# A change to a kernel

A Trainium2 kernel in raw Bass. Each change is traced through the code before it is run; then its result is given, and at the end why.

## The inputs

From the reference program:

~~~python
D_MODEL = 1024
BATCH = 1
SEQ = 512
DEPTH = 1
DEC_BATCH = 8
DEC_SEQ = 1
PAST_LEN = 4096
PAGE_SIZE = 128
D_A = D_MODEL
D_B = D_MODEL
D_C = D_MODEL
K_A = 3
K_B = 31
CHUNK = 128
C_GROUPS = 8
C_HEAD = D_C // C_GROUPS
N_BRANCH = 3
SPLIT_WIDTHS = (D_A, D_A, D_A, D_B, D_B, D_C, D_C, N_BRANCH * D_MODEL)
D_IN_TOTAL = 3 * D_A + 2 * D_B + 2 * D_C + N_BRANCH * D_MODEL
N_EXPERTS = 16
N_EXPERT_GROUPS = 4
EXPERTS_PER_GROUP = N_EXPERTS // N_EXPERT_GROUPS
TOP_K = 2
D_EXPERT = D_MODEL // 2
ALPHA = (2 * DEPTH) ** 0.25
BETA = (8 * DEPTH) ** -0.25
LN_EPS = 1e-5
kernel_name = 'parallel_conv_chunkmlp_moe_decode_step'
_drawn_inputs = setup_inputs
def setup_inputs(seed: int = 0) -> dict:
    key = jax.random.key(seed)
    ks = iter(jax.random.split(key, 40))
    f32 = jnp.float32
    def nrm(shape, scale):
        return jax.random.normal(next(ks), shape, f32) * scale
    return {
        'x_prompt': nrm((BATCH, SEQ, D_MODEL), 1.0),
        'x_sample': nrm((DEC_BATCH, DEC_SEQ, D_MODEL), 1.0),
        'state_conv_a': nrm((DEPTH, DEC_BATCH, K_A - 1, D_A), 1.0),
        'state_conv_b': nrm((DEPTH, DEC_BATCH, K_B - 1, D_B), 1.0),
        'w_in': nrm((DEPTH, D_MODEL, D_IN_TOTAL), D_MODEL ** -0.5),
        'conv_a_w': nrm((DEPTH, K_A, D_A), K_A ** -0.5),
        'w_a_out': nrm((DEPTH, D_A, D_MODEL), BETA * D_A ** -0.5),
        'conv_b_w': nrm((DEPTH, K_B, D_B), K_B ** -0.5),
        'conv_b_bias': nrm((DEPTH, D_B), 0.02),
        'norm_b_g': 1.0 + nrm((DEPTH, D_B), 0.1),
        'norm_b_b': nrm((DEPTH, D_B), 0.02),
        'w_b_out': nrm((DEPTH, D_B, D_MODEL), BETA * D_B ** -0.5),
        'v_norm_g': 1.0 + nrm((DEPTH, D_C), 0.1),
        'v_norm_b': nrm((DEPTH, D_C), 0.02),
        'w_spatial': nrm((DEPTH, C_GROUPS, CHUNK, CHUNK), CHUNK ** -0.5),
        'b_spatial': 1.0 + nrm((DEPTH, C_GROUPS, CHUNK), 0.1),
        'w_c_out': nrm((DEPTH, D_C, D_MODEL), BETA * D_C ** -0.5),
        'w_o': nrm((DEPTH, D_MODEL, D_MODEL), BETA * D_MODEL ** -0.5),
        'ln1_g': 1.0 + nrm((DEPTH, D_MODEL), 0.1),
        'ln1_b': nrm((DEPTH, D_MODEL), 0.02),
        'router_w': nrm((D_MODEL, N_EXPERTS), D_MODEL ** -0.5),
        'router_b': nrm((N_EXPERTS,), 0.01),
        'expert_w_gate': nrm((DEPTH, N_EXPERTS, D_MODEL, D_EXPERT), D_MODEL ** -0.5),
        'expert_w_up': nrm((DEPTH, N_EXPERTS, D_MODEL, D_EXPERT), D_MODEL ** -0.5),
        'expert_w_down': nrm((DEPTH, N_EXPERTS, D_EXPERT, D_MODEL), BETA * D_EXPERT ** -0.5),
        'ln2_g': 1.0 + nrm((DEPTH, D_MODEL), 0.1),
        'ln2_b': nrm((DEPTH, D_MODEL), 0.02),
    }
def setup_inputs(seed=0):
    import zlib
    import numpy as np
    out = dict(_drawn_inputs(seed))
    spreads = {}
    factors = {'norm_b_b': 8.0, 'v_norm_b': 2.778, 'ln2_b': 2.816, 'conv_b_bias': 3.829}
    for name, (base, spread) in spreads.items():
        noise = np.random.default_rng([zlib.crc32(name.encode()), seed]).standard_normal(out[name].shape)
        drawn = base * np.exp(spread * noise) if base else spread * noise
        out[name] = __import__('jax').numpy.asarray(drawn.astype(out[name].dtype))
    for name, factor in factors.items():
        out[name] = (out[name] * factor).astype(out[name].dtype)
    return out
~~~

## The kernel

This version passes the check below. Parts that the changes do not touch are left out, as marked.

~~~python
from contextlib import ExitStack, nullcontext
import concourse.bass as bass
from concourse import mybir
F32 = mybir.dt.float32
F32R = mybir.dt.float32r
BF16 = mybir.dt.bfloat16
I32 = mybir.dt.int32
ALU = mybir.AluOpType
ACT = mybir.ActivationFunctionType
AX = mybir.AxisListType
P = 128
D = 1024
KB = D // P
TP, TS = 512, 8
T = TP + TS
HALF = T // 2
NTB = 5
KA, KC = 3, 31
E, EF = 16, 512
# ... lines 20 to 25 left out
C = 96
PASSES = -(-T // C)
TURN = [PER_GROUP * (t % GROUPS) + t // GROUPS for t in range(E)]
EARLY = E - GROUPS
ALPHA = 2.0 ** 0.25
EPS = 1e-5
# ... lines 32 to 37 stand in the diff
N_GC = N_U + KB
N_GB = N_GC + 2 * KB
# ... lines 40 to 47 stand in the diff
DONE = {name: i + 1 for i, (name, _) in enumerate(ROUNDS)}
TILE = dict(ROUNDS)
BEFORE = {name: next((n for n, t in reversed(ROUNDS[:i]) if t == tile), None) for i, (name, tile) in enumerate(ROUNDS)}
class Tally:
    def __init__(self, eng, sem, start=0):
        self.eng, self.sem, self.base, self.n, self.var = eng, sem, start, 0, None
    def inc(self, ins):
        ins.then_inc(self.sem, 1)
        self.n += 1
    def value(self, lag=0):
        now = self.base + self.n - lag
        return now if self.var is None else self.var + now
    def wait(self, lag=0):
        self.eng.wait_ge(self.sem, self.value(lag))
    def enter(self, i, per):
        self.outer, self.per, self.var, self.n0 = self.n, per, i * per, self.n
    def leave(self, count):
        assert self.n - self.n0 == self.per, (self.n - self.n0, self.per)
        self.var, self.n = None, self.n0 + self.per * count
def rep(ap, axis, n):
    v = ap.unsqueeze(axis)
    shape = list(v.shape)
    shape[axis] = n
    return v.to_broadcast(shape)
def build(nc, x_prompt, x_sample, state_conv_a, state_conv_b, w_in, conv_a_w, w_a_out, conv_b_w, conv_b_bias,
# ... lines 73 to 85 left out
    with ExitStack() as ctx:
# ... lines 87 to 96 left out
        def place(name, where, shape, dt=F32, plus=0):
            return nc.alloc_sbuf_tensor_at(name, shape, dt, offset=at[where] + plus)
        def sb(name, shape, dt=F32):
            size = 1
            for n in shape[1:]:
                size *= n
            region(name, size * (2 if dt == BF16 else 4))
            return place(name, name, shape, dt)
        def sem(name):
            return ctx.enter_context(nc.semaphore(name))
        p_hi, p_lo = place("p_hi", "P_HI", [P, KB, T], F32R), place("p_lo", "P_LO", [P, KB, T], F32R)
        q_hi, q_lo = place("q_hi", "Q_HI", [P, KB, T], F32R), place("q_lo", "Q_LO", [P, KB, T], F32R)
        x_hi, x_lo = place("x_hi", "X_HI", [P, KB, T], F32R), place("x_lo", "X_LO", [P, KB, T], F32R)
        cb = place("cb", "CB", [P, KB, T])
        v = place("v", "V", [P, KB, T])
        m = place("m", "M", [P, KB, T])
        sig_b = place("sig_b", "V", [P, KB, T])
        vt = place("vt", "Q_HI", [P, 4, D])
# ... lines 115 to 121 stand in the diff
        x_tok = place("x_tok", "V", [P, 4, D])
        rows = place("rows", "M", [NROWS, D])
        xs_tok = place("xs_tok", "M", [TS, D], plus=D * 4)
        sb_tok = place("sb_tok", "M", [120, 2, D], plus=2 * D * 4)
# ... lines 126 to 143 left out
        b_pad = sb("b_pad", [P, KC - 1 + T])
        a_pad = sb("a_pad", [P, KA - 1 + T])
        acc_b = sb("acc_b", [P, T])
        acc_a = sb("acc_a", [P, T])
        par = sb("par", [P, KB * NROWS])
        bs = sb("bs", [P, KB, P])
        w00 = sb("w00", [P, KB])
# ... lines 151 to 158 stand in the diff
        std = sb("std", [P, T])
        sums_b = acc_b
        sums = acc_a
        eps_t = sb("eps_t", [P, 2])
        rw = sb("rw", [P, KB, E])
# ... lines 164 to 175 left out
        s_agg = sb("s_agg", [P, 4])
        s_max, s_sum, s_w1, s_w2, s_ps, s_t = (sb(f"s{i}", [P, NTB]) for i in range(6))
# ... lines 178 to 191 stand in the diff
        share_hi = place("share_hi", "Q_HI", [C, 4 * P], F32R, plus=NTB * D * 4 + 4 * C * 4)
        share_lo = place("share_lo", "Q_HI", [C, 4 * P], F32R, plus=NTB * D * 4 + 4 * C * 4 + 4 * P * 4)
        block_mean = place("block_mean", "acc_a", [P, P], plus=960)
        spread = place("spread", "acc_a", [TS, P], plus=960 + P * 4)
        y_out = place("y_out", "b_pad", [C, D], plus=6 * NTB * E * 4)
        u = place("u", "ws_t", [C, EF], plus=2016)
        u_hi = place("u_hi", "ev4", [P, FB, C], F32R, plus=C * 4)
        u_hi_last = place("u_hi_last", "ev0", [P, FB, C], F32R)
        u_lo_last = place("u_lo_last", "bs", [P, FB, C], F32R)
        u_lo = place("u_lo", "par", [P, FB, C], F32R)
        onehot = place("onehot", "acc_a", [P, NTB, C], BF16)
# ... lines 203 to 211 stand in the diff
        assert cursor[0] <= nc.sbuf_usable_end - 64, (cursor[0], nc.sbuf_usable_end)
        pr = [ctx.enter_context(nc.psum_tensor(f"pr{i}", [P, 2, 512], F32)) for i in range(2)]
        work = [ctx.enter_context(nc.psum_tensor(f"work{i}", [P, 2, 512], F32)) for i in range(2)]
        xs_in, rows_in, states_in, spatial_in, late_in = (sem(n) for n in ("xs_in", "rows_in", "states_in", "spatial_in", "late_in"))
        x_in = [sem(f"x_in{b}") for b in range(4)]
        const_ready, pool_chain = sem("const_ready"), sem("pool_chain")
        x_turned, x_rounded, x_split = sem("x_turned"), sem("x_rounded"), sem("x_split")
# ... lines 219 to 224 left out
        round_done = sem("round_done")
        dve_chain = sem("dve_chain")
        setup_done = sem("setup_done")
        summed = sem("summed")
        x_mean_ready, z_ready, sq_ready, zg_ready = (sem(n) for n in ("x_mean_ready", "z_ready", "sq_ready", "zg_ready"))
        wo_in = [sem(f"wo_in{j}") for j in range(4)]
        wo_centred, bias_ready, b_row_in = sem("wo_centred"), sem("bias_ready"), sem("b_row_in")
        tok_std = sem("tok_std")
        var_logits_mm = sem("var_logits_mm")
        centred = sem("centred")
        std_ready = sem("std_ready")
        std_used = sem("std_used")
        v_ready = sem("v_ready")
        tails_ready = sem("tails_ready")
        tails_out = sem("tails_out")
        vt_ready = sem("vt_ready")
        a_split, b_split, c_split, merged_split = sem("a_split"), sem("b_split"), sem("c_split"), sem("merged_split")
        conv_done = sem("conv_done")
# ... lines 243 to 264 left out
        class Pass:
            def __init__(self, tag):
# ... lines 267 to 270 left out
                self.hi = {k: sem(tag + f"{k}_hi") for k in MATRICES}
# ... lines 272 to 275 left out
                self.stored, self.half_stored, self.half_ready = sem(tag + "stored"), sem(tag + "half_stored"), sem(tag + "half_ready")
        first, further = Pass("first_"), Pass("more_")
# ... lines 278 to 285 stand in the diff
        def work_wait(eng, name):
            if BEFORE[name]:
                eng.wait_ge(*READ[BEFORE[name]])
# ... lines 289 to 308 left out
        def rounded(kind, i, last=False, opening=False, slots=None):
            return ring[:, RING_AT[slots or ("last" if last else kind + "0" if opening else kind)][i]]
        def before_chunk(ps, kind, i, t, last=False, second=False):
# ... lines 312 to 323 left out
        def _(sp):
            sp.dma_start(xs_tok[:], x_sample[:, 0, :]).then_inc(xs_in, 16)
            def load_x(b):
                sp.dma_start(x_tok[:, b, :], x_prompt[0, b * P:(b + 1) * P, :]).then_inc(x_in[b], 16)
# ... lines 328 to 349 left out
            def pairs(n0, gate, out_v):
                with sp.Fori(0, KB) as o:
                    load(0, o * 2 + n0, in_v, o * P + gate)
                    load(1, o * 2 + (n0 + 1), out_v, o * P)
            def singles(n0, view, col0):
                with sp.Fori(0, KB // 2) as i:
                    for s in range(2):
                        load(s, i * 2 + (n0 + s), view, i * 2 * P + (col0 + s * P))
            pairs(N_GA, G_A, a_out_v)
            singles(N_U, in_v, C_U)
            sp.dma_start(new_a_sample[0, :, 0:KA - 2, :], state_conv_a[0, :, 1:KA - 1, :]).then_inc(states_out, 16)
            sp.dma_start(new_b_sample[0, :, 0:KC - 2, :], state_conv_b[0, :, 1:KC - 1, :]).then_inc(states_out, 16)
# ... lines 362 to 380 left out
            def load_back():
                sp.dma_start(h_back[:, 0:4, :], h_rows[0:TP, :].rearrange("(b p) n -> p b n", p=P)).then_inc(back_in, 16)
                for i in range(2):
                    sp.dma_start(sh_back[:, i * (CS // 2):(i + 1) * (CS // 2)],
                                 h_rows[TP:T, :].rearrange("s (i c x) -> i s c x", i=2, x=CS // 2)[i]).then_inc(back_in, 16)
# ... lines 386 to 463 left out
        def _(pool):
            chain = Tally(pool, pool_chain)
# ... lines 466 to 492 left out
            pool.iota(c4[:].rearrange("p b (g i) -> p (b g) i", i=PER_GROUP), pattern=[[0, NTB * GROUPS], [-1, PER_GROUP]],
                      base=PER_GROUP, channel_multiplier=0, allow_small_or_imprecise_dtypes=True).then_inc(const_ready, 1)
# ... lines 495 to 504 left out
            pool.iota(iota, pattern=[[1, C]], base=1, channel_multiplier=0,
                      allow_small_or_imprecise_dtypes=True).then_inc(const_ready, 1)
# ... lines 507 to 531 left out
            chain.wait()
            chain.inc(pool.affine_select(out=spread[:], in_=spread[:], compare_op=ALU.is_ge, fill=0.0, base=0,
                                         pattern=[[1, P]], channel_multiplier=-rows_of))
            chain.wait()
# ... lines 536 to 538 left out
            chain.wait()
            chain.inc(pool.affine_select(out=block_mean[:].rearrange("p (s c) -> p s c", c=rows_of), in_=block_mean[:].rearrange("p (s c) -> p s c", c=rows_of),
                                         compare_op=ALU.is_ge, fill=0.0, base=0, pattern=[[-rows_of, TS], [0, rows_of]], channel_multiplier=1))
            chain.wait()
            pool.affine_select(out=block_mean[:].rearrange("p (s c) -> p s c", c=rows_of), in_=block_mean[:].rearrange("p (s c) -> p s c", c=rows_of),
                               compare_op=ALU.is_ge, fill=0.0, base=rows_of - 1, pattern=[[rows_of, TS], [0, rows_of]],
                               channel_multiplier=-1).then_inc(const_ready, 1)
# ... lines 546 to 581 left out
        def _(act):
            act.sem_inc(evacuated, 2)
            def round_w(slot, use, n):
                act.wait_ge(raw_in[slot], use * 16 + 16)
                act.wait_ge(proj_done, n + 1)
                for h in range(2):
                    k = slice(h * KB // 2, (h + 1) * KB // 2)
                    act.activation(w_hi[:, slot, k], raw[:, slot, k], ACT.Copy).then_inc(w_rounded, 1)
            def evacuate(n, src, out, func=ACT.Copy):
                act.wait_ge(proj_done, n + 3)
                act.activation(out, src[:, :, 0:HALF], func).then_inc(evacuated, 1)
            def halves(ap):
                return ap.rearrange("p (h t) -> p h t", h=2)
            act.wait_ge(x_turned, 1)
            act.activation(x_hi[:, :, TP:T], pr[1][:, 0, 0:KB * TS].rearrange("p (k s) -> p k s", s=TS), ACT.Copy).then_inc(x_rounded, 1)
            for b in range(4):
                if b == 3:
# ... lines 599 to 606 stand in the diff
                if r == 1:
                    act.dma_start(ws_nat[:], w_spatial[0].rearrange("g t s -> t g s")).then_inc(spatial_in, 16)
                if r == 2:
# ... lines 610 to 613 left out
                if r == 4:
                    act.dma_start(rw[:], router_w.rearrange("(k p) e -> p k e", p=P)).then_inc(late_in, 16)
                if r == 5:
                    act.dma_start(rb[:], router_b.partition_broadcast(P)).then_inc(late_in, 16)
            def column_block(j, with_loads=False):
                for r, (out, func, g) in enumerate(((halves(ev[0][:]), ACT.Sigmoid, 1), (halves(ev[1][:]), ACT.Copy, 1),
                                                    (None, ACT.Copy, 0), (halves(ev[2][:]), ACT.Copy, 2),
                                                    (halves(ev[3][:]), ACT.Copy, 2), (halves(ev[4][:]), ACT.Copy, 3))):
                    n = j * 6 + r
                    next_w(r % 2, j * 3 + r // 2, n)
# ... lines 624 to 629 stand in the diff
                    evacuate(n, pr[r % 2], out, func)
            column_block(0, with_loads=True)
            with act.Fori(1, KB) as j:
                column_block(j)
            def round_wo(i):
                act.wait_ge(proj_done, N_WO + i + 1)
                for h in range(2):
# ... lines 637 to 647 stand in the diff
                            n = i * 4 + (n0 + 2 * b + s)
                            if last and b and s:
                                round_wo(0)
                            else:
                                next_w(s, i * 2 + (n0 // 2 + b), n)
                            if s == 0:
                                act.wait_ge(gated, mm + 26)
                            evacuate(n, pr[s], halves(ev[2 * b + s][:]), ACT.Copy if s else ACT.Sigmoid)
# ... lines 656 to 661 stand in the diff
                        n = i * 2 + (n0 + s)
                        next_w(s, i + n0 // 2, n)
                        act.wait_ge(gated, i * 2 + (m0 + s + 26))
                        evacuate(n, pr[s], halves(ev[2 * s][:]))
            def root(name, k):
                act.wait_ge(round_done, DONE[name])
# ... lines 668 to 692 stand in the diff
            act.activation(agg[0:1, 0, 0:1], eps_t[0:1, 0:1], ACT.Sqrt)
            for i in range(KB):
# ... lines 695 to 699 left out
                act.activation(m[:, i, :], m[:, i, :], ACT.Copy, scale=par[:, i * NROWS + R_L1G:i * NROWS + R_L1G + 1]).then_inc(zg_ready, 1)
            def rounded_parts(ps, kind, s, use, t, free=(), last=False, chunks=range(CH), opening=False, second=False, slots=None):
                act.wait_ge(ps.landed[kind][s], use * 16 + 16)
                for i in chunks:
                    if i not in free:
                        act.wait_ge(*before_chunk(ps, "up" if slots == "up" else kind, i, t + (1 if slots == "up" else 0), last or slots == "down", second))
                    act.activation(rounded(kind, i, last, opening, slots), chunk(kind, s, i), ACT.Copy).then_inc(ps.hi[kind], 1)
# ... lines 707 to 715 left out
            act.activation(lg[0:E, :].rearrange("p (h t) -> p h t", h=2), pr[0][0:E, :, 0:HALF], ACT.Copy).then_inc(lg_ready, 1)
            act.wait_ge(logits_ready, 1)
            act.activation(probs[:], probs[:], ACT.Exp).then_inc(exp_ready, 1)
            def u_in_last(ps, t, part):
                act.wait_ge(ps.u_turned, t * 2 + 1 + part)
                act.activation(u_hi_last[:, part * FB // 2:(part + 1) * FB // 2].rearrange("p f t -> p (f t)"),
                               pr[1][:, 0, part * FB // 2 * C:(part + 1) * FB // 2 * C], ACT.Copy).then_inc(ps.u_hi_ready, 1)
            def tokens_in(ps, m, t):
                act.wait_ge(ps.turned, t + 2)
                act.activation(hs_hi[:, m % 2].rearrange("p (h k) t -> p h (k t)", h=2), work[0][:, :, 0:KB // 2 * C], ACT.Copy).then_inc(ps.hs_hi_ready, 1)
            def u_in(ps, t):
                act.wait_ge(ps.u_turned, t * 2 + 2)
                act.activation(u_hi[:].rearrange("p f t -> p (f t)"), pr[1][:, 0, 0:FB * C], ACT.Copy).then_inc(ps.u_hi_ready, 2)
            def rows_out(ps, t):
                act.wait_ge(ps.done["down"], t * CH + 2 * CH)
                act.wait_ge(ps.stored, t * 16 + 16)
                act.activation(y_out[:].rearrange("p (h n) -> p h n", h=2), work[1][0:C], ACT.Copy).then_inc(ps.y_ready, 1)
            def last_rows_out(ps, t, q, row0):
                x = E - 1
                for h in range(2):
                    cols = slice(h * D // 2, (h + 1) * D // 2)
                    act.wait_ge(ps.done["down"], t * CH + CH + 2 * (h + 1))
                    act.activation(y_last[:, cols], work[0][0:C, h, :], ACT.Copy).then_inc(ps.half_ready, 1)
                    if ps is first:
                        if h == 0:
                            act.wait_ge(end_mm, 2)
                            act.activation(share_hi[:], pr[1][0:C, 1, :], ACT.Copy).then_inc(end_act, 1)
                        act.activation(y_last_hi[:, cols], work[0][0:C, h, :], ACT.Copy).then_inc(end_act, 1)
                    act.wait_ge(ps.half_ready, q * 2 + (h + 1))
                    act.dma_start(y_rows[bass.ds(x * C + row0, C), cols], y_last[:, cols]).then_inc(ps.half_stored, 16)
# ... lines 746 to 809 left out
            def scaled(b):
                act.wait_ge(var_ready, (3, 5, 6)[b])
                act.activation(y_a[:, b, :], y_a[:, b, :], ACT.Copy, scale=agg[:, b % 2, 3:4]).then_inc(std2_ready, 1)
            def normalised():
# ... lines 814 to 816 left out
                act.activation(sz_in, sy_a, ACT.Copy).then_inc(end_act, 1)
# ... lines 818 to 820 left out
                act.activation(s_agg[:, 1:2], pr[0][:, 0, 2 * CS:2 * CS + 1], ACT.Copy, scale=-1.0).then_inc(end_act, 1)
# ... lines 822 to 844 left out
        def _(pe):
            pe.sem_inc(proj_done, 2)
            pe.wait_ge(const_ready, 1)
# ... lines 848 to 851 left out
            for b in range(4):
                pe.wait_ge(x_in[b], 16)
                if b == 1:
                    pe.wait_ge(x_split, 1)
# ... lines 856 to 858 left out
                if b == 3:
                    pe.wait_ge(x_split, 2)
                    for _ in range(10):
                        pe.transpose(pr[0][:, 0, 0:P], ident[:], ident[:])
            def setup_rows():
# ... lines 864 to 866 left out
                mm.then_inc(round_done, 1)
                pe.wait_ge(states_in, 16)
                for i in range(2):
                    work_wait(pe, f"sb{i}")
# ... lines 871 to 875 left out
                    mm.then_inc(round_done, 1)
            def setup_spatial():
                pe.wait_ge(const_ready, 3)
                pe.wait_ge(conv_done, KB)
                work_wait(pe, "ws0")
                for g in range(KB):
                    mm = pe.transpose(work[TILE["ws0"]][:, g // 4, g % 4 * P:(g % 4 + 1) * P], ws_nat[:, g, :], ident[:])
                mm.then_inc(round_done, 1)
            def project(slot, n, hi, lo, wait_free=True, ready=None):
                if wait_free:
                    pe.wait_ge(evacuated, n + 1)
                for k in range(KB):
                    if k % (KB // 2) == 0:
                        pe.wait_ge(w_split, n * 2 + (5 + k // (KB // 2)))
                    if ready is not None:
                        pe.wait_ge(ready, k + 1)
                    for w, x in ((w_hi, hi), (w_hi, lo), (w_lo, hi)):
                        for h in range(2):
                            mm = pe.matmul(pr[slot][:, h, 0:HALF], w[:, slot, k, :], x[:, k, h * HALF:(h + 1) * HALF],
                                           start=(k == 0 and w is w_hi and x is hi), stop=(k == KB - 1 and w is w_lo))
                mm.then_inc(proj_done, 1)
            def mean(name, z):
                work_wait(pe, name)
                for h in range(2):
                    mm = pe.matmul(work[TILE[name]][:, h, 0:HALF], mean_w[:], z[:, h * HALF:(h + 1) * HALF], start=True, stop=True)
                mm.then_inc(round_done, 1)
            def project_first():
                for h in range(2):
                    pe.wait_ge(x_split, 4 + h)
# ... lines 905 to 916 left out
            with pe.Fori(1, KB) as j:
                for r in range(6):
                    project(r % 2, j * 6 + r, x_hi, x_lo)
            def pairs(n0, count, hi, lo, ready):
                with pe.Fori(0, count) as o:
# ... lines 922 to 929 stand in the diff
            pe.wait_ge(const_ready, 2)
            pe.wait_ge(summed, 1)
            mean("meanV", sums)
            setup_spatial()
# ... lines 934 to 964 stand in the diff
                for i in range(2):
                    g = 2 * q + i
                    for c in range(4):
# ... lines 968 to 981 stand in the diff
                project(i % 2, N_WO + i, q_hi, q_lo, wait_free=i < 2, ready=None if i else merged_split)
            def logits(blocks):
                for k in blocks:
                    for h in range(2):
                        mm = pe.matmul(pr[0][0:E, h, 0:HALF], rw[:, k, :], m[:, k, h * HALF:(h + 1) * HALF],
                                       start=(k == 0), stop=(k == KB - 1))
                return mm
            def turn_rows(b):
                n = P if b < 4 else TS
                work_wait(pe, f"ht{b}")
                for k in range(KB):
                    mm = pe.transpose(work[TILE[f"ht{b}"]][0:n, k // 4, k % 4 * P:(k % 4 + 1) * P], m[:, k, b * P:b * P + n], ident[:])
                mm.then_inc(round_done, 1)
            pe.wait_ge(zg_ready, KB - 1)
            logits((0, 1))
            pe.wait_ge(summed, 5)
# ... lines 998 to 1018 left out
            pe.wait_ge(const_ready, 4)
            work_wait(pe, "pos")
# ... lines 1021 to 1026 left out
            mm.then_inc(round_done, 1)
# ... lines 1028 to 1046 left out
            def product(ps, kind, s, t, hi, lo, out, halves, last=False, chunks=range(CH), lo_waits=False, opening=False, slots=None):
# ... lines 1048 to 1112 left out
            def expert_pass(ps, n0):
# ... lines 1114 to 1152 left out
                if ps is first:
                    pe.wait_ge(const_ready, 6)
# ... lines 1155 to 1208 left out
        def _(dve):
            chain = Tally(dve, dve_chain)
            last = [chain]
            def do(ins, tally=chain):
                tally.inc(ins)
                last[0] = tally
            def settle():
                last[0].wait()
# ... lines 1217 to 1220 left out
            def to(s):
                return tallies[s]
            to_logits, to_mb, to_count, to_slots = (Tally(dve, s) for s in (logits_ready, mb_ready, count_ready, slots_ready))
            to_var, to_fin = (Tally(dve, s) for s in (var_ready, fin_ready))
            def col(k, r):
                return par[:, bass.ds(k * NROWS + r, 1)]
            def blk(t, k, a=0, b=T):
                return t[:, bass.ds(k, 1), a:b].rearrange("p o t -> p (o t)")
# ... lines 1229 to 1234 stand in the diff
            for b in range(4):
                dve.wait_ge(x_rounded, b + 2)
# ... lines 1237 to 1242 stand in the diff
                dve.wait_ge(round_done, DONE[f"sb{i}"])
                for q in range(2):
                    do(dve.tensor_copy(sb_t[:, 4 * i + 2 * q:4 * i + 2 * q + 2].rearrange("p k s c -> p (k s c)"),
                                       work[TILE[f"sb{i}"]][:, q, 0:480]), chain if q == 0 else to(setup_done))
            settle()
            par_k = par[:].rearrange("p (k r) -> p k r", r=NROWS)
# ... lines 1249 to 1258 left out
            def branches(j):
# ... lines 1260 to 1279 left out
                chain.wait(1)
                do(dve.tensor_tensor(blk(p_lo, j), acc_a[:], blk(p_hi, j).bitcast(F32), ALU.subtract), to(a_split))
                do(dve.tensor_scalar(conv_odd, b_pad[:, 1:1 + TP], col(j, R_CONVB + 1), None, ALU.mult))
                for k in range(2, KC - 1):
                    acc = conv_odd if k % 2 else conv_even
                    chain.wait(1)
                    do(dve.scalar_tensor_tensor(acc, b_pad[:, k:k + TP], col(j, R_CONVB + k), acc, ALU.mult, ALU.add))
                chain.wait(1)
# ... lines 1288 to 1301 left out
            def centre(name, z):
                dve.wait_ge(round_done, DONE[name])
# ... lines 1304 to 1317 left out
            def whiten(z, k):
                dve.wait_ge(std_ready, k)
                settle()
                do(dve.reciprocal(std[:], std[:]))
                settle()
                do(dve.tensor_tensor(z[:], z[:], rep(std[:], 1, KB), ALU.mult), to(std_used))
                settle()
            def affine(z, k, g, b, tally):
                do(dve.tensor_scalar(z[:, k, :], z[:, k, :], col(k, g), col(k, b), ALU.mult, ALU.add), tally)
            def merge(n0, o, b, how):
                dve.wait_ge(evacuated, o * 2 + (n0 + 1 + 3))
                gate, prod = ev[2 * b], ev[2 * b + 1]
                if how == "first":
                    do(dve.tensor_tensor(blk(m, o), gate[:], prod[:], ALU.mult), gates)
                    return
                do(dve.tensor_tensor(gate[:], gate[:], prod[:], ALU.mult))
                settle()
                do(dve.tensor_tensor(blk(m, o), blk(m, o), gate[:], ALU.add), gates)
                if how == "last":
                    settle()
                    split(blk(m, o), blk(q_hi, o), blk(q_lo, o), to(merged_split))
                    settle()
                    do(dve.scalar_tensor_tensor(blk(m, o), blk(x_hi, o).bitcast(F32), ALPHA, x_mean[:], ALU.mult, ALU.subtract))
                    settle()
                    do(dve.scalar_tensor_tensor(blk(m, o), blk(x_lo, o).bitcast(F32), ALPHA, blk(m, o), ALU.mult, ALU.add))
# ... lines 1343 to 1351 left out
            dve.wait_ge(round_done, DONE["ws0"])
            do(dve.tensor_copy(ws_t[:].rearrange("p (h g) t -> p h (g t)", h=2), work[TILE["ws0"]][:]), to(setup_done))
            squares(v, sq)
            sum_blocks(sq, sums, sq)
# ... lines 1356 to 1370 stand in the diff
                dve.wait_ge(round_done, DONE[f"sp{q}"])
                do(dve.tensor_tensor(v[:, 2 * q:2 * q + 2, 0:TP].rearrange("p g (c t) -> p g c t", c=4),
                                     work[TILE[f"sp{q}"]][:].rearrange("p g (c t) -> p g c t", c=4),
                                     rep(bs[:, 2 * q:2 * q + 2, :], 2, 4), ALU.add), to(spatial_read))
# ... lines 1375 to 1377 left out
            dve.wait_ge(tails_out, 80)
            for i in range(KB):
                dve.wait_ge(evacuated, N_U + i + 3)
# ... lines 1381 to 1400 left out
            def centre_weights(k):
                part, col_k = wo[k // 4][:, k % 4, :], w_mean[:, k:k + 1]
                do(dve.tensor_reduce(col_k, part, AX.X, ALU.add))
                settle()
                do(dve.tensor_scalar(col_k, col_k, 1.0 / D, None, ALU.mult))
# ... lines 1406 to 1415 stand in the diff
                if 3 <= o < 7:
                    dve.wait_ge(wo_in[o - 3], 32)
                    for k in (2 * o - 6, 2 * o - 5):
                        centre_weights(k)
            dve.wait_ge(round_done, DONE["biasL"])
            do(dve.scalar_tensor_tensor(b_logit[:], work[TILE["biasL"]][:, 0, 0:E], float(D), rb[:], ALU.mult, ALU.add), Tally(dve, bias_ready, 1))
# ... lines 1422 to 1438 left out
            def low_parts(ps, kind, s, t, chunks=range(CH), last=False, opening=False, slots=None):
                for i in chunks:
                    dve.wait_ge(ps.hi[kind], t * CH + (i + 1))
# ... lines 1442 to 1444 left out
            for b in range(NTB):
                n = P if b < 4 else TS
                dve.wait_ge(round_done, DONE[f"ht{b}"])
# ... lines 1448 to 1466 left out
            def behind(ins):
                chain.wait(1)
                do(ins())
            dve.wait_ge(const_ready, 4)
# ... lines 1471 to 1497 left out
            dve.wait_ge(round_done, DONE["pos"])
# ... lines 1499 to 1518 left out
            def take_ids(ps, m, t):
                dve.wait_ge(ps.ids_mm, t + 1)
                with nc.allow_low_precision(reason="whole numbers"):
                    dve.tensor_reduce(ids[:, m % 2:m % 2 + 1], pr[1][0:C, 1, 0:2], AX.X, ALU.add).then_inc(ps.ids_ready, 1)
            def tokens_low(ps, m, t):
                dve.wait_ge(ps.hs_hi_ready, t + 1)
                part = lambda x: x[:, m % 2].rearrange("p (h k) t -> p h (k t)", h=2)
                dve.tensor_tensor(part(hs_lo), work[0][:, :, 0:KB // 2 * C], part(hs_hi).bitcast(F32), ALU.subtract).then_inc(ps.hs_lo_ready, 1)
# ... lines 1527 to 1665 left out
            def partial(b, landed):
                dve.wait_ge(y_a_in[b], landed)
                to = y_a[:, b, :] if landed == 16 else z_tile[b][:].rearrange("p h t -> p (h t)")
# ... lines 1669 to 1781 left out
    for i, shape in enumerate(_OUTS):
# ... lines 1783 to 1786 left out
~~~

## The check

Each version is built for the chip and then run in the instruction-level simulator with its race detector on. The run must end, and the outputs must be finite and agree with the reference within bounds. A version can fail by a data race, a semaphore race, a deadlock, NaN or inf, wrong values, a read of memory that it has not written, or a refusal by the build. The simulator fills memory that was never written with NaN and refuses most reads of bytes that still belong to an earlier tile.

## Change 1, to the kernel above

~~~diff
--- before.py
+++ after.py
@@ -32,6 +32,7 @@
 A_BG, A_CG, A_H, B_VAL, B_GATE, C_U, C_V, G_A, G_B, G_C = (D * i for i in range(10))
 R_CONVB, R_CONVA, R_BIAS, R_NBG, R_NBB, R_VG, R_VB, R_L1G, R_L1B, R_STA = 0, 31, 34, 35, 36, 37, 38, 39, 40, 41
 NROWS = R_STA + 2 * TS
+N_TAIL = 38 + 10 + TS
 N_S1 = 0
 N_GA = N_S1 + 6 * KB
 N_U = N_GA + 2 * KB
@@ -40,8 +41,8 @@
 N_WO = N_GB + 2 * KB
 N_END = N_WO + KB
 ROUNDS = [("rows", 1), ("sb0", 0), ("sb1", 1), ("meanV", 0),
-          ("ws0", 1), ("varV", 1), ("meanB", 0), ("meanX", 0), ("varB", 1),
-          ("vt0", 0), ("vt1", 1), ("vt2", 0), ("vt3", 1), ("tailB", 0), ("tailA", 1), ("tailV", 0),
+          ("ws0", 1), ("varV", 1), ("meanB", 0), ("meanX", 0),
+          ("vt0", 1), ("vt1", 0), ("vt2", 1), ("vt3", 0), ("tails", 1), ("varB", 0),
           ("sp0", 1), ("sp1", 0), ("sp2", 1), ("sp3", 0),
           ("biasL", 0), ("ht0", 1), ("ht1", 0), ("ht2", 1), ("ht3", 0), ("ht4", 1),
           ("pos", 0)]
@@ -115,7 +116,7 @@
         sq = place("sq", "Q_LO", [P, KB, T])
         wo = [place("wo0", "CB", [P, KB // 2, D]), place("wo1", "V", [P, KB // 2, D])]
         b_row = place("b_row", "V", [P, D])
-        tails = place("tails", "Q_LO", [38, 3, D])
+        tails = place("tails", "Q_LO", [N_TAIL, D])
         raw = place("raw", "RING", [P, 2, KB, P])
         w_hi = place("w_hi", "RING", [P, 2, KB, P], F32R, plus=2 * D * 4)
         w_lo = place("w_lo", "RING", [P, 2, KB, P], F32R, plus=4 * D * 4)
@@ -151,8 +152,9 @@
         ws_t = sb("ws_t", [P, KB, P])
         ident = sb("ident", [P, P])
         mean_w = sb("mean_w", [P, P])
-        tail_b = sb("tail_b", [P, KB, 38])
-        tail_a = sb("tail_a", [P, KB, 10])
+        tail_all = sb("tail_all", [P, KB, N_TAIL])
+        tail_b, tail_a, tail_v = tail_all[:, :, 0:38], tail_all[:, :, 38:48], tail_all[:, :, 48:N_TAIL]
+        x_sum = sb("x_sum", [P, NTB])
         samp_b = sb("samp_b", [P, KB, TS])
         samp_a = sb("samp_a", [P, KB, TS])
         samp_t = sb("samp_t", [P, KB, TS])
@@ -178,14 +180,14 @@
         slot_a, slot_b, slot_early, slot_ready = (sb(n, [P, NTB], I32) for n in ("slot_a", "slot_b", "slot_early", "slot_ready"))
         ids = sb("ids", [C, 2], I32)
         count_i = sb("count_i", [P, 1], I32)
-        h_tok = [place("h_tok0", "tail_b", [P, D]), place("h_tok1", "RING", [P, D], plus=5 * D * 4),
+        h_tok = [place("h_tok0", "tail_all", [P, D]), place("h_tok1", "RING", [P, D], plus=5 * D * 4),
                  place("h_tok2", "bs", [P, D]), place("h_tok3", "ws_t", [P, D]), place("h_tok4", "ev0", [TS, D])]
         hs_hi = place("hs_hi", "ev0", [P, 2, KB, C], F32R)
         hs_lo = place("hs_lo", "bs", [P, 2, KB, C], F32R)
         silu = place("silu", "ev3", [C, EF])
-        hs = place("hs", "tail_b", [C, D])
+        hs = place("hs", "tail_all", [C, D])
         hs_second = place("hs_second", "b_pad", [C, D], plus=6 * NTB * E * 4)
-        y_last = place("y_last", "tail_b", [C, D])
+        y_last = place("y_last", "tail_all", [C, D])
         y_last_hi = place("y_last_hi", "Q_HI", [C, D], F32R, plus=2 * WB)
         y_last_lo = place("y_last_lo", "Q_HI", [C, D], F32R, plus=2 * WB + D * 4)
         share_tok = place("share_tok", "Q_HI", [P, 4, C], plus=NTB * D * 4)
@@ -203,9 +205,10 @@
         iota = ev[4][:, 0:C]
         lg = ev[3]
         x_mean = ev[4]
-        mean_r = sb("mean_r", [P, P], F32R)
+        x_spread = place("x_spread", "b_pad", [P, NTB, P])
         w_mean = sb("w_mean", [P, KB])
         rw_b = place("rw_b", "acc_b", [P, KB, E])
+        rw_s = place("rw_s", "acc_b", [P, E], plus=KB * E * 4)
         b_logit = sb("b_logit", [P, E])
         r_tok = sb("r_tok", [P, NTB])
         agg = sb("agg", [P, 2, 4])
@@ -278,8 +281,8 @@
         block = ctx.enter_context(nc.Block())
         READ = {"rows": (setup_done, 1), "sb0": (setup_done, 2), "sb1": (setup_done, 3),
                 "ws0": (setup_done, 4), "meanV": (centred, 1), "varV": (std_ready, 1),
-                "meanB": (centred, 2), "varB": (std_ready, 2), "meanX": (x_mean_ready, 1), "biasL": (bias_ready, 2),
-                "tailB": (tails_ready, 1), "tailA": (tails_ready, 2), "tailV": (tails_ready, 3)}
+                "meanB": (centred, 2), "varB": (std_ready, 2), "meanX": (x_mean_ready, 2), "biasL": (bias_ready, 2),
+                "tails": (tails_ready, 1)}
         READ.update({f"vt{c}": (vt_ready, c + 1) for c in range(4)})
         READ.update({f"sp{q}": (spatial_read, q + 1) for q in range(4)})
         READ.update({f"ht{b}": (h_tok_ready, b + 1) for b in range(NTB)})
@@ -599,8 +602,6 @@
                     round_w(0, 0, 0)
                 act.wait_ge(x_turned, b + 2)
                 act.activation(x_hi[:, :, b * P:(b + 1) * P], x_tile[b][:].rearrange("p h (k t) -> p (h k) t", t=P), ACT.Copy).then_inc(x_rounded, 1)
-            act.wait_ge(const_ready, 2)
-            act.activation(mean_r[:], mean_w[:], ACT.Copy).then_inc(x_rounded, 1)
             def next_w(s, use, n):
                 round_w(1 - s, use if s == 0 else use + 1, n + 1)
             def late_load(r):
@@ -624,6 +625,8 @@
                     if with_loads:
                         late_load(r)
                     if out is None:
+                        if with_loads:
+                            act.wait_ge(x_split, 7)
                         out = v[:, bass.ds(j, 1), :].rearrange("p o (h t) -> p (o h) t", h=2)
                     else:
                         act.wait_ge(gated, j * 3 + g)
@@ -637,11 +640,11 @@
                     k = slice(h * KB // 2, (h + 1) * KB // 2)
                     act.wait_ge(wo_centred, KB // 2 * (h + 1))
                     act.activation(w_hi[:, i % 2, k], wo[h][:, :, i * P:(i + 1) * P], ACT.Copy).then_inc(w_rounded, 1)
-            def gate_pairs(n0, m0, count, with_b=False, last=False):
+            def gate_pairs(n0, m0, count, with_b=False, last=False, between=None):
                 if last:
                     gate_pairs(n0, m0, count - 2)
                     n0, m0 = n0 + 2 * count - 4, m0 + count - 2
-                with (nullcontext(0) if last else act.Fori(0, count // 2)) as i:
+                with (nullcontext(0) if last or between else act.Fori(0, count // 2)) as i:
                     for b in range(2):
                         mm = i * 2 + (m0 + b)
                         for s in range(2):
@@ -656,6 +659,8 @@
                         if with_b:
                             act.wait_ge(b_normed, i * 2 + (b + 1))
                             act.activation(sig_b[:, bass.ds(i * 2 + b, 1), :], cb[:, bass.ds(i * 2 + b, 1), :], ACT.Sigmoid).then_inc(b_sig, 1)
+                        if between and b == 0:
+                            between()
             def singles(n0, m0, count):
                 with act.Fori(0, count // 2) as i:
                     for s in range(2):
@@ -668,25 +673,29 @@
                 if k:
                     act.wait_ge(std_used, k)
                 act.activation(halves(std[:]), work[TILE[name]][:, :, 0:HALF], ACT.Sqrt, bias=eps_t[:, 0:1]).then_inc(std_ready, 1)
+            def spread_mean():
+                root("varV", 0)
+                act.wait_ge(x_split, 7)
+                act.wait_ge(conv_done, KB)
+                act.activation(x_spread[:], rep(x_sum[:], 2, P), ACT.Copy, scale=ALPHA / D).then_inc(x_rounded, 1)
             gate_pairs(N_GA, 0, 4)
-            gate_pairs(N_GA + 8, 4, 2)
-            root("varV", 0)
+            gate_pairs(N_GA + 8, 4, 2, between=spread_mean)
             gate_pairs(N_GA + 12, 6, 2)
             act.wait_ge(round_done, DONE["meanX"])
-            act.activation(halves(x_mean[:]), work[TILE["meanX"]][:, :, 0:HALF], ACT.Copy, scale=ALPHA).then_inc(x_mean_ready, 1)
-            root("varB", 1)
+            act.activation(x_mean[:, 0:TP], work[TILE["meanX"]][:, 0, :], ACT.Copy).then_inc(x_mean_ready, 1)
+            act.activation(x_mean[:, TP:T], work[TILE["meanX"]][:, 1, 0:TS], ACT.Copy).then_inc(x_mean_ready, 1)
             for c in range(4):
                 act.wait_ge(round_done, DONE[f"vt{c}"])
                 act.activation(vt[:, c, :].rearrange("p (h t) -> p h t", h=2), work[TILE[f"vt{c}"]][:], ACT.Copy).then_inc(vt_ready, 1)
-            for i, (name, k) in enumerate((("tailB", 38), ("tailA", 10), ("tailV", 8))):
-                act.wait_ge(round_done, DONE[name])
-                act.activation(tails[0:k, i, :].rearrange("p (h t) -> p h t", h=2), work[TILE[name]][0:k], ACT.Copy).then_inc(tails_ready, 1)
-            act.wait_ge(tails_ready, 3)
-            act.dma_start(new_b_prompt[0, 0], tails[0:30, 0, :]).then_inc(tails_out, 16)
-            act.dma_start(new_b_sample[0, :, KC - 2, :], tails[30:38, 0, :]).then_inc(tails_out, 16)
-            act.dma_start(new_a_prompt[0, 0], tails[0:2, 1, :]).then_inc(tails_out, 16)
-            act.dma_start(new_a_sample[0, :, KA - 2, :], tails[2:10, 1, :]).then_inc(tails_out, 16)
-            act.dma_start(new_v_sample[0, :, 0, :], tails[0:8, 2, :]).then_inc(tails_out, 16)
+            act.wait_ge(round_done, DONE["tails"])
+            act.activation(tails[:].rearrange("p (h t) -> p h t", h=2), work[TILE["tails"]][0:N_TAIL], ACT.Copy).then_inc(tails_ready, 1)
+            root("varB", 1)
+            act.wait_ge(tails_ready, 1)
+            act.dma_start(new_b_prompt[0, 0], tails[0:30]).then_inc(tails_out, 16)
+            act.dma_start(new_b_sample[0, :, KC - 2, :], tails[30:38]).then_inc(tails_out, 16)
+            act.dma_start(new_a_prompt[0, 0], tails[38:40]).then_inc(tails_out, 16)
+            act.dma_start(new_a_sample[0, :, KA - 2, :], tails[40:48]).then_inc(tails_out, 16)
+            act.dma_start(new_v_sample[0, :, 0, :], tails[48:56]).then_inc(tails_out, 16)
             singles(N_U, 8, 8)
             gate_pairs(N_GC, 16, 8, with_b=True)
             gate_pairs(N_GB, 24, 8, last=True)
@@ -922,8 +931,8 @@
                     project(0, o * 2 + n0, x_hi, x_lo)
                     pe.wait_ge(ready, KB)
                     project(1, o * 2 + (n0 + 1), hi, lo)
-            def singles(n0, hi, lo):
-                with pe.Fori(0, KB // 2) as i:
+            def singles(n0, count, hi, lo):
+                with pe.Fori(0, count) as i:
                     for s in range(2):
                         project(s, i * 2 + (n0 + s), hi, lo)
             pairs(N_GA, 3, p_hi, p_lo, a_split)
@@ -934,31 +943,30 @@
             pairs(N_GA + 6, 2, p_hi, p_lo, a_split)
             pe.wait_ge(summed, 2)
             mean("varV", sums)
+            pairs(N_GA + 10, 1, p_hi, p_lo, a_split)
             pe.wait_ge(summed, 3)
             mean("meanB", sums_b)
-            pairs(N_GA + 10, 3, p_hi, p_lo, a_split)
+            pairs(N_GA + 12, 2, p_hi, p_lo, a_split)
             pe.wait_ge(x_rounded, 6)
             work_wait(pe, "meanX")
-            for k in range(KB):
-                for x in (x_hi, x_lo):
-                    for h in range(2):
-                        mm = pe.matmul(work[TILE["meanX"]][:, h, 0:HALF], mean_r[:], x[:, k, h * HALF:(h + 1) * HALF],
-                                       start=(k == 0 and x is x_hi), stop=(k == KB - 1 and x is x_lo))
-            mm.then_inc(round_done, 1)
-            pe.wait_ge(summed, 4)
-            mean("varB", sums)
+            for b in range(4):
+                pe.transpose(work[TILE["meanX"]][:, 0, b * P:(b + 1) * P], x_spread[:, b, :], ident[:])
+            pe.transpose(work[TILE["meanX"]][:, 1, 0:TS], x_spread[0:TS, 4, :], ident[0:TS, 0:TS]).then_inc(round_done, 1)
             pe.wait_ge(v_ready, KB)
             for c in range(4):
                 work_wait(pe, f"vt{c}")
                 for g in range(KB):
                     mm = pe.transpose(work[TILE[f"vt{c}"]][:, g // 4, g % 4 * P:(g % 4 + 1) * P], v[:, g, c * P:(c + 1) * P], ident[:])
                 mm.then_inc(round_done, 1)
-            for name, src in (("tailB", tail_b[:]), ("tailA", tail_a[:]), ("tailV", v[:, :, TP:T])):
-                work_wait(pe, name)
-                k = src.shape[2]
-                for g in range(KB):
-                    mm = pe.transpose(work[TILE[name]][0:k, g // 4, g % 4 * P:(g % 4 + 1) * P], src[:, g, :], ident[:])
-                mm.then_inc(round_done, 1)
+            pe.wait_ge(v_ready, KB + 1)
+            work_wait(pe, "tails")
+            for g in range(KB):
+                mm = pe.transpose(work[TILE["tails"]][0:N_TAIL, g // 4, g % 4 * P:(g % 4 + 1) * P], tail_all[:, g, :], ident[:])
+            mm.then_inc(round_done, 1)
+            pe.wait_ge(summed, 4)
+            mean("varB", sums)
+            project(0, N_U, x_hi, x_lo)
+            project(1, N_U + 1, x_hi, x_lo)
             pe.wait_ge(vt_ready, 4)
             for q in range(4):
                 work_wait(pe, f"sp{q}")
@@ -968,14 +976,12 @@
                         mm = pe.matmul(work[TILE[f"sp{q}"]][:, i, c * P:(c + 1) * P], vt[:, c, g * P:(g + 1) * P], ws_t[:, g, :],
                                        start=True, stop=True)
                 mm.then_inc(round_done, 1)
-            singles(N_U, x_hi, x_lo)
+            singles(N_U + 2, KB // 2 - 1, x_hi, x_lo)
             pairs(N_GC, KB, q_hi, q_lo, c_split)
             pairs(N_GB, KB, p_hi, p_lo, b_split)
             pe.wait_ge(bias_ready, 1)
             work_wait(pe, "biasL")
-            for k in range(KB):
-                mm = pe.matmul(work[TILE["biasL"]][:, 0, 0:E], mean_w[:], rw_b[:, k, :], start=(k == 0), stop=(k == KB - 1))
-            mm.then_inc(round_done, 1)
+            pe.matmul(work[TILE["biasL"]][:, 0, 0:E], mean_w[:], rw_s[:], start=True, stop=True).then_inc(round_done, 1)
             for i in range(KB):
                 if i >= 2:
                     pe.wait_ge(z_ready, i - 1)
@@ -1229,6 +1235,7 @@
             do(dve.memset(b_pad[:, 0:KC - 1], 0.0))
             do(dve.memset(a_pad[:, 0:KA - 1], 0.0))
             do(dve.memset(mb[:], 0.0))
+            do(dve.memset(x_sum[:], 0.0))
             dve.wait_ge(x_rounded, 1)
             do(dve.tensor_tensor(x_lo[:, :, TP:T], pr[1][:, 0, 0:KB * TS].rearrange("p (k s) -> p k s", s=TS),
                                  x_hi[:, :, TP:T].bitcast(F32), ALU.subtract), to(x_split))
@@ -1237,6 +1244,9 @@
                 block_b = slice(b * P, (b + 1) * P)
                 do(dve.tensor_tensor(x_lo[:, :, block_b], x_tile[b][:].rearrange("p h (k t) -> p (h k) t", t=P),
                                      x_hi[:, :, block_b].bitcast(F32), ALU.subtract), to(x_split))
+            settle()
+            do(dve.tensor_reduce(x_sum[:, 0:4], x_tok[:], AX.X, ALU.add), to(x_split))
+            do(dve.tensor_reduce(x_sum[0:TS, 4:5], xs_tok[:], AX.X, ALU.add), to(x_split))
             dve.wait_ge(round_done, DONE["rows"])
             do(dve.tensor_copy(par[:], work[1][:, 0, 0:KB * NROWS]), to(setup_done))
             for i in range(2):
@@ -1356,15 +1366,17 @@
             merge(N_GA, 3, 1, "first")
             sum_blocks(cb, sums_b, sq)
             merge(N_GA, 4, 0, "first")
+            whiten(v, 1)
+            merge(N_GA, 5, 1, "first")
+            for k in range(KB):
+                affine(v, k, R_VG, R_VB, to(v_ready))
+            settle()
+            do(dve.tensor_copy(tail_v, v[:, :, TP:T]), to(v_ready))
             centre("meanB", cb)
             squares(cb, sq)
+            merge(N_GA, 6, 0, "first")
             dve.wait_ge(round_done, DONE["varV"])
             sum_blocks(sq, sums, sq)
-            merge(N_GA, 5, 1, "first")
-            whiten(v, 1)
-            for k in range(KB):
-                affine(v, k, R_VG, R_VB, to(v_ready))
-            merge(N_GA, 6, 0, "first")
             merge(N_GA, 7, 1, "first")
             whiten(cb, 2)
             for q in range(4):
@@ -1406,10 +1418,13 @@
                 settle()
                 dve.tensor_scalar(part, part, col_k, None, ALU.subtract).then_inc(wo_centred, 1)
             dve.wait_ge(late_in, 32)
-            dve.tensor_tensor(rw_b[:], rw[:], par_k[:, :, R_L1B:R_L1B + 1].to_broadcast([P, KB, E]), ALU.mult).then_inc(bias_ready, 1)
+            do(dve.tensor_tensor(rw_b[:], rw[:], par_k[:, :, R_L1B:R_L1B + 1].to_broadcast([P, KB, E]), ALU.mult))
+            settle()
+            do(dve.tensor_reduce(rw_s[:], rw_b[:].rearrange("p k e -> p e k"), AX.X, ALU.add), Tally(dve, bias_ready))
+            last[0] = chain
+            dve.wait_ge(x_mean_ready, 2)
             do(dve.memset(r_tok[:], 1.0))
             do(dve.memset(probs[:], 0.0))
-            dve.wait_ge(x_mean_ready, 1)
             for o in range(KB):
                 merge(N_GB, o, o % 2, "last")
                 settle()
~~~

### Trace

1. Hunks in order.
   - `N_TAIL` = 56. `ROUNDS` is reordered: one `tails` round replaces three, and `varB` moves behind `tails`.
   - `tails` becomes [56, D] in `Q_LO`. `tail_all` holds the b, a and v tails, and `x_sum` [P,5] is new.
   - `x_spread` sits at `b_pad` and `rw_s` in `acc_b`; `mean_r` is gone. `READ` changes for `meanX` and `tails`.
   - ACT: the `mean_r` rounding goes, an `x_split` 7 wait is added, `gate_pairs` gets `between`, `spread_mean` is new, and `x_mean` is copied in two parts. `root("varB", 1)` now follows the vt and tails evacuations.
   - PE: `meanX` becomes five transposes, `varB` follows `tails`, two N_U projections move before `sp`, and `biasL` is one matmul.
   - DVE: row sums of x and the copy to `tail_v` are new, whiten/affine of `v` come earlier, and `rw_s` is reduced.

2. Do round counts match PE order? PE issues meanV 4, ws0 5, varV 6, meanB 7, meanX 8, vt0..vt3 9..12, tails 13, varB 14, sp0..sp3 15..18. `ROUNDS` lists exactly these. Tile predecessors: meanX←meanB (`centred` 2), vt0←varV (`std_ready` 1), vt1←meanX (`x_mean_ready` 2), tails←vt2 (`vt_ready` 3), varB←vt3 (`vt_ready` 4). All have printed producers.

3. x sums. `x_split` reaches 1 for samples, 5 after four blocks, and 7 after the two reduces. `x_tok` shares `V` with `v`, and the first ACT write of `v` waits `x_split` 7, so it follows the reads. `xs_tok` in `M` is read before any merge writes `m`, on the same DVE. Rows 8..127 of `x_sum` column 4 come from the memset. `x_rounded` is 1+4, plus one in `spread_mean`, which makes 6; PE waits 6.

4. `x_spread` is 5·128·4 = 2560 bytes at `b_pad` (2200 bytes), so it can run into `a_pad`. ACT waits `conv_done` KB. The increment stands in lines left out. Transposing a row-constant block gives the token mean on every partition; the sample part is [8,128] with an 8×8 identity into bank 1. Shapes agree, and both `x_mean` copies read written columns.

5. Does the early whiten deadlock? DVE after merge 4 waits `std_ready` 1. ACT evacuates pair 4, then `between()` runs `root("varV", 0)`. PE issues varV after pair 4 with `summed` 2 and `setup_done` 4, both earlier on DVE. Pair 5 then flows: PE pair 5, ACT evacuation, merge 5. `meanB` needs `summed` 3, given before merge 4. No cycle appears.

6. Late part: PE does varB, N_U and N_U+1 before `sp`. ACT passes varB (14) and enters `singles`, rounding weights for N_U+1. The evacuations there need `gated` 34 and 35, meaning merges 6 and 7, which DVE performs before `whiten(cb, 2)`. This also progresses.

7. `Q_LO` holds both `sq` and `tails`. Formerly ACT ran `root("varB", 1)` before the tails evacuation, and varB needs `summed` 4, which DVE gives after consuming `sq`. Now the tails activation precedes `root("varB", 1)`. What orders it behind DVE's use of `sq`?
   - DVE: `do(dve.tensor_copy(tail_v, ...), to(v_ready))` gives 9; then `centre("meanB", cb)`, `squares(cb, sq)`, merge 6, `sum_blocks(sq, sums, sq)`.
   - PE tails waits `v_ready` 9 and `vt_ready` 3. Before that, meanX waits `centred` 2 and `x_rounded` 6. None of these follows `squares(cb, sq)`; `wait_ge(summed, 4)` stands after tails.
   - ACT: `wait_ge(round_done, DONE["tails"])`, 13, then writes `tails[:]`.

8. Could `gated` supply the order? Column block j=0 waits 1, 2, 3, the first of them before any gate has run, so the count is seeded, likely with a base of 3; 24 gates make 27. Pair mm waits mm+26: pair 7 needs 33, six merges, 0..5. Merge 5 precedes `squares(cb, sq)`. Merge 6, which follows it, is first demanded by `singles` at 34, after the tails write. `evacuate` waits only on `proj_done`. The vt copies wait only on PE rounds, whose waits are those above.

9. The bytes: `sq` is [P,8,520] fp32, 16640 bytes per partition from `Q_LO`; `tails` is 4096 bytes on partitions 0..55 from the same offset. ACT's write therefore overlaps DVE's write of `sq` and its reads in `sum_blocks`. The Trainium skill states that engines run independently and order each other only by semaphores. Should the write land mid-use, it would corrupt the sums for varB, or the tails themselves would be overwritten.

10. Remaining places. `rw_s` sits at byte 512 of `acc_b`, is 64 bytes, and is reduced after `settle()`; `bias_ready` 1 gates PE. Summing over k before the mean matmul equals the former accumulation. `hs` over `tail_all` covers dead setup buffers. Space grows by a few hundred bytes less the removed 512-byte `mean_r`. `tail_v` is complete before PE via `v_ready` 9.

11. Weighing: the counts and the means hold, and no deadlock was found. The moved varB wait no longer orders ACT's write of `tails` behind the DVE use of `sq`, and none of the waits traced in steps 7 and 8 does. Missing order exists on every schedule, so the race detector should meet it before any value comparison. The unseen weight-split producer is a hidden path; the printed merges and affines contain no such work for DVE. The forecast is a data race in `Q_LO`.

Verdict before the run: it fails with a data race (chance of passing: 8 in 100).

### Result

The version failed with a data race.

~~~text
RaceCondition: Single-core race (core 0)
WRITE(tails_64) without proper synchronization with prior op READ(sq_60) which is DVE instruction #411, but this WRITE is only synchronized with DVE instructions through #406.
Prior Instruction I-9509 : DVE TensorTensor wait:S[dve_chain]>=337 out=[dt.float32@acc_a_105_set:[[520, 128], [1, 520]]] in=[dt.float32@sq_60_set:[[4160, 128], [1, 520]], dt.float32@sq_60_set+520:[[4160, 128], [1, 520]]] op=AluOpType.add  update:S[summed]++1
Current Instruction I-1924 : ACT Activation wait:S[round_done]>=13 out=[dt.float32@tails_64_set:[[1024, 56], [1, 1024]]] in=[dt.float32@work1_set:[[1024, 56], [1, 1024]], 0, 1, 0] func=ActivationFunctionType.Copy  update:S[tails_ready]++1
~~~

## Trying a fix

Steps 7 to 9 found this fault. In the message, the unordered read of `sq_60` is DVE #411, the add with `summed`++1; ACT's write of `tails_64`, waiting `round_done` 13, covers DVE only through #406. ACT needs `summed` 4 before that write; waiting there keeps the new round order.

~~~diff
--- before.py
+++ after.py
@@ -689,4 +689,5 @@
                 act.activation(vt[:, c, :].rearrange("p (h t) -> p h t", h=2), work[TILE[f"vt{c}"]][:], ACT.Copy).then_inc(vt_ready, 1)
             act.wait_ge(round_done, DONE["tails"])
+            act.wait_ge(summed, 4)
             act.activation(tails[:].rearrange("p (h t) -> p h t", h=2), work[TILE["tails"]][0:N_TAIL], ACT.Copy).then_inc(tails_ready, 1)
             root("varB", 1)
~~~

`summed` 4 follows the last read of `sq`, and DVE rewrites `Q_LO` only after `tails_out` 80. DVE reaches the count with meanB, varV and pair 6, all issued before ACT stands at this wait, so no cycle forms. No count or space changes. The remaining risk is a second hidden fault, chiefly `x_spread` over `b_pad` and `a_pad`, whose `conv_done` producer stands in left-out lines. A pass is likely. Chance of passing: 84 in 100.

The patched version passed the check.

The pass confirms that the wait for `summed` 4 removes the reported race and that no deadlock or wrong value follows in the simulator; the patched version was not run on a chip. The patch cures the fault. It rules out an overlap of ACT's `tails` copy with DVE's use of `sq`, which the shared bytes do not allow. That `Q_LO` is rewritten only after `tails_out` 80 rests partly on left-out lines. No hunk was tested alone.

## Why change 1 failed

The deciding rule comes from the message and the Trainium skill's architecture overview: engines order each other only through semaphores, and unsynchronised access to one memory is a real hazard. Before the change, ACT ran `root("varB", 1)` ahead of the tails copies, and the `varB` round it awaited required `summed` 4. A chip run could corrupt the variance sums or the tails, depending on timing (not run).

The trace in hindsight. The forecast was right. Steps 7 and 8 decided it and hold: step 7 on the waits that the `tails` round needs, step 8 on `gated`, where pair 7 waits 33, which is 27 plus merges 0 to 5. The base of 3 in step 8 is inferred, since the seeding lines are left out.

Step 2 says too much in "All have printed producers": the increment of `centred`, on which `meanX` waits through `meanB`, is not printed, and most of the body of `centre` is left out. Step 4 rested on an unseen `conv_done` increment, and step 10's "dead setup buffers" partly on left-out lines. The message settles the pair in `Q_LO`. The patched version's pass supports the no-deadlock findings of steps 5 and 6 and the mean arithmetic of step 4 in the simulator.

To carry over. When rounds are reordered and a wait moves behind a write, list every buffer placed at the same region as the written one, and check that some remaining wait still follows the other engine's last use of it.
